# A change to a kernel

A Trainium2 kernel in raw Bass. Each change is traced through the code before it is run; then its result is given, and at the end why.

## The inputs

From the reference program:

~~~python
D_MODEL = 1024
BATCH = 1
SEQ = 256
DEPTH = 2
GMLP_GROUPS = 8
GMLP_GROUP_DIM = 64
GMLP_WIDTH = GMLP_GROUPS * GMLP_GROUP_DIM
CHUNK = 128
MLA_HEADS = 8
QK_NOPE_DIM = 64
QK_ROPE_DIM = 32
V_HEAD_DIM = 64
Q_LORA_RANK = 384
KV_LORA_RANK = 256
QK_HEAD_DIM = QK_NOPE_DIM + QK_ROPE_DIM
MLA_WIDTH = MLA_HEADS * V_HEAD_DIM
ROPE_THETA = 10000.0
Q_BLOCK = 128
IN_SPLITS = (
    GMLP_WIDTH,
    2 * GMLP_WIDTH,
    2 * GMLP_WIDTH + Q_LORA_RANK,
    2 * GMLP_WIDTH + Q_LORA_RANK + KV_LORA_RANK,
    2 * GMLP_WIDTH + Q_LORA_RANK + KV_LORA_RANK + QK_ROPE_DIM,
    2 * GMLP_WIDTH + Q_LORA_RANK + KV_LORA_RANK + QK_ROPE_DIM + D_MODEL,
)
IN_TOTAL = 2 * GMLP_WIDTH + Q_LORA_RANK + KV_LORA_RANK + QK_ROPE_DIM + 2 * D_MODEL
DENSE_FF = 2752
N_EXPERTS = 8
TOP_K = 2
EXPERT_FF = 3584
MOE_BLOCK = 128
N_DENSE = (DEPTH + 1) // 2
N_MOE = DEPTH // 2
EPS = 1e-6
kernel_name = "hybrid_gmlp_mla_moe_block"
_drawn_inputs = setup_inputs
def setup_inputs(seed: int = 0) -> dict:
    key = jax.random.key(seed)
    ks = iter(jax.random.split(key, 32))
    L, D = DEPTH, D_MODEL
    def nrm(shape, scale):
        return jax.random.normal(next(ks), shape, jnp.float32) * scale
    return {
        "x": nrm((BATCH, SEQ, D), 1.0),
        "c": nrm((BATCH, D), 1.0),
        "positions": jnp.broadcast_to(jnp.arange(SEQ, dtype=jnp.int32)[None, :], (BATCH, SEQ)),
        "ada_w": nrm((L, D, 6 * D), D ** -0.5),
        "ada_b": nrm((L, 6 * D), 0.02),
        "norm_mix_pre": 1.0 + nrm((L, D), 0.05),
        "norm_mix_post": 1.0 + nrm((L, D), 0.05),
        "norm_ffn_pre": 1.0 + nrm((L, D), 0.05),
        "norm_ffn_post": 1.0 + nrm((L, D), 0.05),
        "w_in": nrm((L, D, IN_TOTAL), D ** -0.5),
        "gmlp_ln_g": 1.0 + nrm((L, GMLP_WIDTH), 0.05),
        "gmlp_ln_b": nrm((L, GMLP_WIDTH), 0.02),
        "gmlp_ws": nrm((L, GMLP_GROUPS, CHUNK, CHUNK), CHUNK ** -0.5),
        "gmlp_bs": 1.0 + nrm((L, GMLP_GROUPS, CHUNK), 0.02),
        "mla_q_norm": 1.0 + nrm((L, Q_LORA_RANK), 0.05),
        "mla_w_uq": nrm((L, Q_LORA_RANK, MLA_HEADS * QK_HEAD_DIM), Q_LORA_RANK ** -0.5),
        "mla_kv_norm": 1.0 + nrm((L, KV_LORA_RANK), 0.05),
        "mla_w_ukv": nrm((L, KV_LORA_RANK, MLA_HEADS * (QK_NOPE_DIM + V_HEAD_DIM)), KV_LORA_RANK ** -0.5),
        "w_branch_a": nrm((L, GMLP_WIDTH, D), GMLP_WIDTH ** -0.5),
        "w_branch_b": nrm((L, MLA_WIDTH, D), MLA_WIDTH ** -0.5),
        "w_out": nrm((L, D, D), D ** -0.5),
        "ffn_w_gate": nrm((N_DENSE, D, DENSE_FF), D ** -0.5),
        "ffn_w_up": nrm((N_DENSE, D, DENSE_FF), D ** -0.5),
        "ffn_w_down": nrm((N_DENSE, DENSE_FF, D), DENSE_FF ** -0.5),
        "moe_router": nrm((N_MOE, D, N_EXPERTS), D ** -0.5),
        "moe_router_bias": nrm((N_MOE, N_EXPERTS), 0.01),
        "moe_w1": nrm((N_MOE, N_EXPERTS, D, EXPERT_FF), D ** -0.5),
        "moe_w3": nrm((N_MOE, N_EXPERTS, D, EXPERT_FF), D ** -0.5),
        "moe_w2": nrm((N_MOE, N_EXPERTS, EXPERT_FF, D), EXPERT_FF ** -0.5),
    }
def setup_inputs(seed=0):
    import zlib
    import numpy as np
    out = dict(_drawn_inputs(seed))
    spreads = {}
    factors = {'mla_q_norm': 5.888, 'gmlp_ln_b': 2.67}
    for name, (base, spread) in spreads.items():
        noise = np.random.default_rng([zlib.crc32(name.encode()), seed]).standard_normal(out[name].shape)
        drawn = base * np.exp(spread * noise) if base else spread * noise
        out[name] = __import__('jax').numpy.asarray(drawn.astype(out[name].dtype))
    for name, factor in factors.items():
        out[name] = (out[name] * factor).astype(out[name].dtype)
    return out
~~~

## The kernel

This version passes the check below. Parts that the changes do not touch are left out, as marked.

~~~python
import itertools
from contextlib import ExitStack
import numpy as np
import concourse.bass as bass
from concourse import mybir
P = 128
D = 1024
SEQ = 256
T = SEQ // P
K = D // P
L = 2
GROUPS, GDIM = 8, 64
# ... lines 13 to 23 left out
FF_TILES = [(g, c) for g, w in enumerate(FF_SIZES) for c in range((w + P - 1) // P)]
# ... lines 25 to 31 left out
GRP = 512
NG = FF_EXP // GRP
SPARE = 4
ITEMS = EXPERTS + SPARE
CH = 2048
# ... lines 37 to 70 left out
UNIT_AT = {u: i for i, u in enumerate(UNIT_ORDER)}
def mixer_chunks(l):
# ... lines 73 to 83 left out
    for name in GATE_ORDER:
        out.append((name, "w_" + name[:2], (l, int(name[2])), CH))
    out += [(f"wo{j}", "w_o", (l, j), CH) for j in range(4)]
    return [((f"m{l}." + n), t, i, e) for n, t, i, e in out]
def ffn_chunks():
    out = []
    for j, w in enumerate(FF_SIZES):
        at = FF_SIZES[:j].count(w)
        for kind in ("fg", "fu"):
# ... lines 93 to 97 left out
CHUNK = {name: s for s, (name, _, _, _) in enumerate(WEIGHTS)}
# ... lines 99 to 106 left out
def stream():
    out = [("first", 0, k) for k in range(K)]
    for s in range(PLAIN, NW):
        for a, (_, _, at) in enumerate(ADA_AT):
            if s in at:
                out.append(("ada", a, at.index(s)))
        out.append(("w", s, 0))
    return out
STREAM = stream()
RAW_OF = {(kind, n, q): r for r, (kind, n, q) in enumerate(STREAM)}
# ... lines 117 to 123 left out
def raw_ring():
    out, free, fills, last = [], [(0, slot) for slot in FIRST_PLACES], [0] * PLACES, [None] * PLACES
    turn = {slot: k for k, slot in enumerate(FIRST_PLACES)}
# ... lines 127 to 129 left out
    def take(r, slot, full):
        free.append((r + (1 if r < NR and STREAM[r][0] != "w" else HELD), slot))
        out.append((slot, full, fills[full], last[slot]))
        last[slot] = r
    for r in range(NR + ITEMS * PER_ITEM):
# ... lines 135 to 137 left out
        for z in range(2 if in_pair(r) else 1):
            if c + z in JOINS:
                free.append((-1, JOINS[c + z]))
# ... lines 141 to 154 left out
LAST_IN = [max(r for r, (s, *_) in enumerate(RING) if s == slot) for slot in range(PLACES)]
GATES = [(l, v) for l, v in ADA if v in (G_M, G_F)]
def spot(kind, g, half=1):
    if kind == "w2":
        c = 6 * (g + 1) + 4 + half
    else:
        c = 6 * g + (0 if kind == "w1" else 2) + half
    return c if c < 4 else c - 2
def item_order():
    out = []
    for g in range(NG):
        out += [(spot(kind, g, h), kind, g, h) for kind in ("w1", "w3") for h in range(2)]
        if g:
            out += [(spot("w2", g - 1, h), "w2", g - 1, h) for h in range(2)]
    return out
LAST = [(PER_ITEM - 2 + h, "w2", NG - 1, h) for h in range(2)]
# ... lines 171 to 174 left out
UNITS_ALL = EXPERTS * NG
SMALL_ITEMS = (0,) + tuple(range(LARGE, EXPERTS))
# ... lines 177 to 179 left out
def units():
    out, at = [], [0, 0]
    for n in range(UNITS_ALL):
        small = n in SMALL_AT
        item, g = divmod(at[small], NG)
        out.append(((SMALL_ITEMS if small else LARGE_ITEMS)[item], g))
        at[small] += 1
    return out
UNITS = units()
FIRST = {i: UNITS.index((i, 0)) for i in range(EXPERTS)}
FINAL = {i: UNITS.index((i, NG - 1)) for i in range(EXPERTS)}
END = EXPERTS - 1
SMALL = [i in SMALL_ITEMS for i, _ in UNITS]
N_LARGE = [SMALL[:n].count(False) for n in range(UNITS_ALL + 1)]
N_SMALL = [SMALL[:n].count(True) for n in range(UNITS_ALL + 1)]
PREPS = (0, 1, 5, 2, 6, 3, 7, 4)
PREP_OF = {i: p for p, i in enumerate(PREPS)}
PREP_AT = {i: (n, n + 1, n + 2, n + 3) for i, n in {1: 2, 5: 5, 2: 10, 6: 18, 3: 23, 7: 30, 4: 35}.items()}
SELECT_AT, ROWS_AT = ({at[z]: i for i, at in PREP_AT.items()} for z in range(2))
TURN_AT = {at[2 + h]: (i, h) for i, at in PREP_AT.items() for h in range(2)}
FINISH = sorted((i for i in range(EXPERTS) if i != END), key=FINAL.get)
FINISHED = {i: f + 1 for f, i in enumerate(FINISH)}
FINISH_AT = {FINAL[i] + 2: i for i in FINISH}
CLEAR_AT = PREP_AT[END][1] + 1
ROWS_OUT = {}
for _n in range(UNITS_ALL):
    if _n in FINISH_AT:
        ROWS_OUT[FINISH_AT[_n]] = 16 * (len(ROWS_OUT) + 1)
    if _n == CLEAR_AT:
        ROWS_OUT[END] = 16 * (len(ROWS_OUT) + 1)
ALL_ROWS = max(ROWS_OUT.values())
def same_kind_before(order, i):
# ... lines 212 to 221 stand in the diff
SPLIT_CHUNKS = [c for c in range(ITEMS * PER_ITEM) if c not in PLAIN_CHUNKS]
SPLIT_NO = {c: z for z, c in enumerate(SPLIT_CHUNKS)}
Y_BANK = (3, 5)
X_FIRST = (4, 7, 4, 7)
X_BANK = (1, 3)
CQ_BANK, KR_BANK, V_BANK, U_BANK = (0, 5), (1, 6), (2, 3), (4, 7)
FG_BANK, FU_BANK = (0, 1), (2, 7)
R_BANK = (0, 5)
GATHER_BANK = (7, 6, 1, 2)
QT_BANK, KT_BANK = (1, 2, 3, 4), (5, 6, 0, 1)
S_BANK = {0: 2, 2: 3, 3: 4, 1: 5, 4: 0, 5: 1}
PT_BANK = {0: 2, 2: 3, 3: 4, 1: 5, 4: 4, 5: 5}
BR_BANK = (0, 1, 2, 4)
GATE_BANK = {("a", 0): (6, 7), ("b", 0): (3, 7), ("a", 1): (6, 4), ("b", 1): (3, 7)}
MERGED_BANK = ((4, 6), (0, 7))
AB_BANK = ((5, 0), (1, 2))
def build(nc, A, out):
    with ExitStack() as ctx:
        def sb(name, shape, dt=f32):
            return ctx.enter_context(nc.sbuf_tensor(name, shape, dt))
        def sem(name):
            return ctx.enter_context(nc.semaphore(name))
        def place():
            return -(-nc.sbuf_base // 32) * 32
        raw_at = place()
# ... lines 247 to 252 left out
        r3 = sb("r3", [P, T * D])
# ... lines 254 to 259 left out
        gate_m = sb("gate_m", [P, D])
# ... lines 261 to 272 left out
        before = sb("before", [P, P])
# ... lines 274 to 302 left out
        ps = ctx.enter_context(nc.psum_tensor("ps", [P, 8, 512], f32))
# ... lines 304 to 311 left out
        qk = r3[:, 0:NQ].rearrange("p (t h d) -> p t h d", t=T, h=HEADS + 1)
        k_tok = r4[:, 0:T * HEADS * QKD].rearrange("p (t h d) -> p t h d", t=T, h=HEADS)
        pT = r3[:, 0:4 * 512].rearrange("p (u s) -> p u s", u=4)
        lat = r4[:, 0:T * LATC * P].rearrange("p (t d) -> p t d", t=T)
        S = r4[:, :].rearrange("p (u s) -> p u s", u=4)
        v_tok = r5[:, :].rearrange("p (t d) -> p t d", t=T)
        qT = r6[0:QKD, 0:HEADS * SEQ].rearrange("p (h s) -> p h s", h=HEADS)
        kT = r6[0:QKD, HEADS * SEQ:2 * HEADS * SEQ].rearrange("p (h s) -> p h s", h=HEADS)
        ln_g, ln_b = r6[:, HEADS * SEQ:HEADS * SEQ + GW], r6[:, HEADS * SEQ + GW:HEADS * SEQ + 2 * GW]
        merged = r6[:, HEADS * SEQ:2 * HEADS * SEQ].rearrange("p (t d) -> p t d", t=T)
        y_exp = r6[:, 0:T * D].rearrange("p (t d) -> p t d", t=T)
        xn = r6[:, T * D:2 * T * D].rearrange("p (t d) -> p t d", t=T)
        o_sb = xn
        x_rows = cbc
        ws = r7[:, :].rearrange("p (g t) -> p g t", g=GROUPS)
        gate_f = r7
        c_row = r7[0:1, :]
        x_scaled = r7[:, :].rearrange("p (t d) -> p t d", t=T)
        early = [r4[:, 320:320 + 2 * (QR + KVR + ROPE)], r3[:, 0:2 * GW], r6[:, 0:1344], r3[:, 1024:1024 + 2 * GW],
                 r6[:, 1344:2688], r5[:, 0:2 * GW], r6[:, 2688:4032], gate_m[:, 0:2 * GW]]
        diag = r4[:, 4 * 512 - T * P:].rearrange("p (t s) -> p t s", t=T)
        slots_i, eidx_i = r4[:, 0:P].bitcast(i32), r4[:, P:P + EXPERTS].bitcast(i32)
        tok_i = r4[:, P + EXPERTS:P + EXPERTS + T].bitcast(i32)
        ang = r4[:, 2 * P:2 * P + T * HALF].rearrange("p (t d) -> p t d", t=T)
        hs = [(r2 if g == NG - 1 else r3)[:, at:at + GRP] for g in range(NG)
# ... lines 337 to 342 stand in the diff
        y_rows = {False: r5[:, :], True: gate_m[:, 0:GRP]}
        no_rows = r3[:, 1536:1536 + GRP]
        half_rows_y = rows_y.rearrange("r (q d) -> (r q) d", q=2)
        E = EXPERTS
        def routing_tiles():
            at = [0]
            def tile(*shape):
                n = int(np.prod(shape))
                v = r4[:, 1024 + at[0]:1024 + at[0] + n]
                at[0] += n
                return v.rearrange("p (a b) -> p a b", a=shape[0]) if len(shape) == 2 else (
                    v.rearrange("p (a b c) -> p a b c", a=shape[0], b=shape[1]) if len(shape) == 3 else v)
            ex, sel, lg, rank = tile(T, E), tile(T, E), tile(T, E), tile(T, E)
            wra, wrb = tile(K, E), tile(K, E)
            at[0] += K * E
            bw, base = tile(E), tile(E)
            cmp, eq = tile(T, E, E), tile(T, E, E)
            second, ov, orank, ee, one, w3 = tile(1), tile(E), tile(E), tile(E, E), tile(SPARE, E), tile(T, SPARE, E)
            which = ee[:, 0:SPARE, :]
            info_f = tile(ITEMS + 1)
            slot_x, gate_x, over = tile(T, E), tile(T, E), tile(T, E)
            cnt, order, capx, perm = tile(E), tile(E), tile(E), tile(E, E)
            which_choice, choice_tab = tile(T, E, E), tile(T, E)
            return (ex, sel, lg, rank, wra, wrb, bw, base, cmp, eq, second, ov, orank, ee, one, w3, which, info_f, slot_x, gate_x,
                    over, cnt, order, capx, perm, which_choice, choice_tab)
# ... lines 368 to 372 left out
        def hT_small(n):
            return b_whole[0][:, 6:8, 0:P] if n == UNITS_ALL - 1 else b_whole[0][:, 4:6, 0:P]
# ... lines 375 to 429 left out
        used = sem("used")
# ... lines 431 to 455 left out
        m_gt, m_gtc, m_silu, m_hb, m_t, m_hh, m_h = (sem(n) for n in ("m_gt", "m_gtc", "m_silu", "m_hb", "m_t", "m_hh", "m_h"))
# ... lines 457 to 463 left out
        m_sm = sem("m_sm")
# ... lines 465 to 471 left out
        def _(sp):
# ... lines 473 to 499 left out
            for r, (kind, n, q) in enumerate(STREAM):
# ... lines 501 to 508 left out
                if kind == "first":
                    src, e = A["w_first"][q], CH
                elif kind == "ada":
                    l, v = ADA[n]
                    src, e = A["w_ada"][l, v, q], CH
                else:
                    _, t, (a, b), e = WEIGHTS[n]
                    src = A[t][a, b]
                sp.dma_start(raw_of(r, e), src).then_inc(raw_full[RING[r][0]], 16)
                if kind == "first":
                    early_load(q)
            def moe_load(r, kind, e, g, half):
                paired = in_pair(r)
                if paired and half:
                    return
                at = slice(0, 2 * CH) if paired else slice(half * CH, (half + 1) * CH)
                slot_free(r)
                if paired:
                    slot_free(r + 1)
                src = A["moe_" + kind]
                src = src[e, g, :, at] if isinstance(e, int) else \
                    src[bass.ds(e, 1), g, :, at].rearrange("e p n -> p (e n)")
                sp.dma_start(pair_of(r) if paired else raw_of(r), src).then_inc(raw_full[RING[r][1]], 16)
            expert = {0: 0}
            def unit_loads(n, kinds):
                for kind in kinds:
                    i, g = UNITS[n]
                    for half in range(2):
                        moe_load(NR + unit_chunk(n, kind, half), kind, expert[i], g, half)
# ... lines 538 to 551 stand in the diff
                    at = slice(half * 512, (half + 1) * 512)
                    sp.dma_start(out[0, t * P:(t + 1) * P, at], o_sb[:, t, at]).then_inc(out_done, 16)
            sp.wait_ge(route_ready, 1)
            spare = sp.value_load(info[0:1, ITEMS:ITEMS + 1], min_val=0, max_val=SPARE)
            store(0)
            with sp.If(spare > 0):
                for i in range(EXPERTS, ITEMS):
                    with sp.If(spare > i - EXPERTS):
                        item_loads(i, sp.value_load(info[0:1, i:i + 1], min_val=0, max_val=EXPERTS - 1))
                store(1)
                sp.wait_ge(out_done, 128)
            sp.wait_ge(out_done, 64)
        @block.gpsimd
        def _(pool):
            def load_ws(l):
                pool.dma_start(r7[:, :], A["ws"][l]).then_inc(ws_in, 16)
            def load_ln(l):
                pool.dma_start(ln_g, A["ln_g"][l:l + 1].to_broadcast([P, GW])).then_inc(ln_in, 16)
                pool.dma_start(ln_b, A["ln_b"][l:l + 1].to_broadcast([P, GW])).then_inc(ln_in, 16)
            def spread_gate(g, dst, s):
                pool.wait_ge(gv_ready, g + 1)
                pool.dma_start(gate_rows[g], gv[:, g, :]).then_inc(gate_out, 16)
                pool.wait_ge(gate_out, 16 * (g + 1))
                pool.dma_start(dst[:, :], gate_rows[g:g + 1].rearrange("o p k -> o (p k)").to_broadcast([P, D])).then_inc(s, 16)
            def mask_ws(l):
# ... lines 577 to 627 left out
            for dst, quarter in ((cosT, 0.25), (sinT, 0.0)):
# ... lines 629 to 632 left out
                for c, src in ((C1, ang[:, :, :]), (C2, r), (C3, r)):
                    link(pool.tensor_scalar(turn, dst[:, :, :], -c, None, ALU.mult))
                    link(pool.tensor_tensor(r, src, turn, ALU.add))
# ... lines 636 to 644 left out
            spread_gate(0, gate_m, gate_m_in)
# ... lines 646 to 648 left out
            spread_gate(2, gate_m, gate_m_in)
# ... lines 650 to 658 left out
            (ex, sel, lg, rank, wra, wrb, bw, base, cmp, eq, second, ov, orank, ee, one, w3, which, info_f, slot_x, gate_x,
# ... lines 660 to 696 left out
            for n in range(UNITS_ALL):
# ... lines 698 to 709 left out
            for t in range(T):
                for c, dst in enumerate((y_exp[:, t, :], y_second[t][:, :])):
# ... lines 712 to 716 left out
        def _(act):
# ... lines 718 to 731 left out
            def moe_hi(*chunks):
                for c in chunks:
                    if c in SPLIT_NO:
                        r, s = NR + c, split_at(c)
                        wait_full(act, r)
                        act.wait_ge(used, split_used(s - NHIGH))
                        act.activation(high_of(s), raw_of(r), ACT.Copy).then_inc(hi_done, 1)
            def item_hi(i, lo_c, hi_c):
                moe_hi(*range(i * PER_ITEM + lo_c, i * PER_ITEM + hi_c))
# ... lines 741 to 754 left out
            def square_half(src, half, acc):
                act.activation(scratch_m[:, half, :], src, ACT.Square, scale=D ** -0.5, accum_out=acc[:, half:half + 1]).then_inc(sq_done, 1)
# ... lines 757 to 806 left out
            for half in range(2):
                act.wait_ge(c_full, half + 1)
                act.activation(cbc[:, half * 512:(half + 1) * 512], ps[:, V_BANK[half], :], ACT.Silu).then_inc(cact_ready, 1)
# ... lines 810 to 931 left out
            def ffn():
# ... lines 933 to 941 left out
                for j, w in enumerate(FF_SIZES):
# ... lines 943 to 947 left out
                    for t in range(T):
                        act.activation(ff_rows(j, t), ps[:, FG_BANK[t], 0:w], ACT.Silu).then_inc(silu_done, 1)
# ... lines 950 to 982 left out
                p, small = PREP_OF[i], i in SMALL_ITEMS
                act.wait_ge(m_gath, 2 * p + h + 1)
                owner = {6: 0, 7: 5}.get(i)
                if owner is not None:
                    act.wait_ge(used, NW + last_up_chunk(owner) + 1)
                elif small:
                    wait_emptied(act, LAST_IN[HIDDEN_AT])
                if not small and i > 1:
                    act.wait_ge(m_x, 2 * (i - 1))
                for kk in range(4):
                    k = 4 * h + kk
                    m = act.activation(x_small(i)[:, k, :] if small else x_staged[:, k, :],
                                       ps[:, 3, kk * P:kk * P + (HALF_CAP if small else P)], ACT.Identity,
                                       scale=AB[:, 3, 0, k:k + 1], bias=AB[:, 3, 1, k:k + 1])
                m.then_inc(m_xf, 1)
            def rows_hi(i, h):
                act.wait_ge(m_xf, 2 * PREP_OF[i] + h - 1)
                owner = {3: 1, 4: 2}.get(i)
                if owner is not None:
                    act.wait_ge(used, NW + last_up_chunk(owner) + 1)
                else:
                    act.wait_ge(used, NW + max(LAST_IN[TURNED_AT:]) - NR + 1)
                k = slice(4 * h, 4 * h + 4)
                act.activation(x_pair(i)[0][:, k, :], x_staged[:, k, :], ACT.Copy).then_inc(m_xh, 1)
            def hidden_hi(n):
                act.wait_ge(m_t, n + 1)
                act.activation(bTh[:, 0:4, 0:P], ps[:, 2, :].rearrange("p (c s) -> p c s", c=4), ACT.Copy).then_inc(m_hh, 1)
            def small_silu(n):
                act.activation(h_small, ps[:, 0, 0:GRP // 2], ACT.Silu).then_inc(m_silu, 1)
            def small_turned(n):
                act.wait_ge(m_t, n + 1)
                act.activation(hT_small(n), ps[:, 2, 0:GRP // 2].rearrange("p (c s) -> p c s", c=2), ACT.Copy).then_inc(m_h, 1)
            def weighted_y(i):
                small, before_ = i in SMALL_ITEMS, same_kind_before(FINISH, i)
                act.wait_ge(used, NW + unit_chunk(FINAL[i], "w2", 1) + 1)
                if before_ is not None:
                    act.wait_ge(rows_out, ROWS_OUT[before_])
                if small:
                    act.activation(y_rows[True], ps[:, 6, :], ACT.Identity, scale=held[:, i, 2:3]).then_inc(m_yc, 1)
                else:
                    act.activation(y_rows[False].rearrange("p (c s) -> p c s", c=2), ps[:, 4:6, :], ACT.Identity,
                                   scale=held[:, i, 2:3]).then_inc(m_yc, 1)
            def up_done(n, kind):
                act.wait_ge(used, NW + unit_chunk(n, kind, 1) + 1)
            def unit(n):
                i, g = UNITS[n]
                b = max(6 * n - 2, 0)
                if n:
                    moe_hi(b + 2)
                else:
                    moe_hi(3, 4)
                if n in FINISH_AT:
                    weighted_y(FINISH_AT[n])
# ... lines 1036 to 1049 stand in the diff
                if n in TURN_AT:
                    rows_scaled(*TURN_AT[n])
                moe_hi(after if n else 5)
                if n in TURN_AT and TURN_AT[n][0] in LARGE_ITEMS:
                    rows_hi(*TURN_AT[n])
                if n == UNITS_ALL - 1:
                    small_turned(n)
                if n:
                    moe_hi(after + 1)
            def spare_x(i, h):
                act.wait_ge(m_xf, i * 2 + h - 1)
                act.activation(hTh[:, 4 * h:4 * h + 4, 0:P],
                               r3[:, 512 * h:512 * h + 512].rearrange("p (k s) -> p k s", k=4), ACT.Copy).then_inc(m_xh, 1)
            def spare_hidden_hi(i, g):
                act.wait_ge(m_t, i * NG + g + 1)
                act.activation(bTh[:, hslots(g), 0:P], ps[:, 6, :].rearrange("p (c s) -> p c s", c=4), ACT.Copy).then_inc(m_hh, 1)
            def spare_item(i):
                for h in range(2):
                    spare_x(i, h)
                item_hi(i, 0, 2)
                at = [2]
                def upto_c(c):
                    item_hi(i, at[0], c + 1)
                    at[0] = max(at[0], c + 1)
                for g in range(NG):
                    c = spot("w1", g)
                    upto_c(min(c + 2, PER_ITEM - 1))
                    act.wait_ge(used, i * PER_ITEM + (NW + c + 1))
                    act.activation(hs[g], ps[:, g % 2, :], ACT.Silu).then_inc(m_silu, 1)
# ... lines 1079 to 1101 left out
            for n in range(UNITS_ALL):
# ... lines 1103 to 1123 left out
        def _(dve):
# ... lines 1125 to 1189 left out
            def upto(name, ahead=2):
                while done[0] < min(CHUNK[name] + ahead + 1, NW):
                    s = done[0]
                    for a, (_, _, at) in enumerate(ADA_AT):
# ... lines 1194 to 1203 left out
            def mean_square(src, scratch, at, width):
                return dve.scalar_tensor_tensor(scratch, src, 1.0 / width, src, ALU.mult, ALU.mult, accum_out=ms[:, at:at + 1])
# ... lines 1206 to 1313 left out
            def mixer(l):
# ... lines 1315 to 1446 left out
                if l == 0:
                    turnover(0, "m0.wo3", gate_m, gate_m_in, 0)
            def ffn():
# ... lines 1450 to 1456 left out
                for j, w in enumerate(FF_SIZES):
# ... lines 1458 to 1472 left out
            (ex, sel, lg, rank, wra, wrb, bw, base, cmp, eq, second, ov, orank, ee, one, w3, which, info_f, slot_x, gate_x,
# ... lines 1474 to 1501 left out
            mixed(2, 0, "m1.wo3", gate_m)
# ... lines 1503 to 1507 left out
            mixed(2, 1, "m1.wo3", gate_m)
# ... lines 1509 to 1566 left out
            def spare_experts():
# ... lines 1568 to 1571 left out
                for t in range(T):
                    m = dve.scalar_tensor_tensor(w3[:, t], over[:, t, :].unsqueeze(1).to_broadcast([P, SPARE, E]), 1.0 - HALF_CAP,
                                                 one, ALU.add, ALU.mult)
                link(m)
                for t in range(T):
                    m = dve.scalar_tensor_tensor(w3[:, t, 1, 0:1], second, -float(P), w3[:, t, 1, 0:1], ALU.mult, ALU.add)
                link(m)
            def spare_tables():
                link(dve.reduce_sum(pos_tab[:, :, E:ITEMS], w3, AX))
                link(dve.tensor_scalar(pos_tab[:, :, E:ITEMS], pos_tab[:, :, E:ITEMS], -1.0, None, ALU.add))
                for t in range(T):
                    m = dve.tensor_tensor(w3[:, t], gate_x[:, t, :].unsqueeze(1).to_broadcast([P, SPARE, E]), one, ALU.mult)
                link(m)
                link(dve.reduce_sum(gate_tab[:, :, E:ITEMS], w3, AX))
# ... lines 1586 to 1630 left out
                dve.wait_ge(m_gath, i * 2 + h + 1)
                for kk in range(4):
                    k = 4 * h + kk
                    m = dve.tensor_scalar(r3[:, k * P:(k + 1) * P], ps[:, 6 if h else 7, kk * P:(kk + 1) * P],
                                          AB[:, 3, 0, k:k + 1], AB[:, 3, 1, k:k + 1], ALU.mult, ALU.add)
                m.then_inc(m_xf, 1)
            def rows_lo(i, h):
                dve.wait_ge(m_xh, 2 * (i - 1) + h + 1)
                k = slice(4 * h, 4 * h + 4)
                high, low = x_pair(i)
                dve.tensor_tensor(low[:, k, :], x_staged[:, k, :], high[:, k, :].bitcast(f32), ALU.subtract).then_inc(m_x, 1)
            def spare_x(i, h):
                dve.wait_ge(m_xh, 2 * len(LARGE_ITEMS) + 2 * (i - EXPERTS) + h + 1)
                dve.tensor_tensor(hTl[:, 4 * h:4 * h + 4, 0:P], r3[:, 512 * h:512 * h + 512].rearrange("p (k s) -> p k s", k=4),
                                  hTh[:, 4 * h:4 * h + 4, 0:P].bitcast(f32), ALU.subtract).then_inc(m_x, 1)
            def hidden(n):
                dve.wait_ge(m_silu, n + 1)
                dve.wait_ge(used, NW + unit_chunk(n, "w3", 1) + 1)
                dve.tensor_tensor(h_large, h_large, ps[:, 1, :], ALU.mult).then_inc(m_hb, 1)
            def hidden_lo(n):
                dve.wait_ge(m_hh, N_LARGE[n + 1])
                if N_LARGE[n] == 0:
                    wait_emptied(dve, LAST_IN[HIDDEN_AT])
                dve.tensor_tensor(bTl[:, 0:4, 0:P], ps[:, 2, :].rearrange("p (c s) -> p c s", c=4),
                                  bTh[:, 0:4, 0:P].bitcast(f32), ALU.subtract).then_inc(m_h, 1)
            def small_hidden(n):
                dve.wait_ge(m_silu, n + 1)
                dve.wait_ge(used, NW + unit_chunk(n, "w3", 1) + 1)
                dve.tensor_tensor(h_small, h_small, ps[:, 1, 0:GRP // 2], ALU.mult).then_inc(m_sm, 1)
            def spare_hidden(i, g):
                a = hs[g]
                dve.wait_ge(m_silu, i * NG + g + 1)
                dve.wait_ge(used, i * PER_ITEM + (NW + spot("w3", g) + 1))
                dve.tensor_tensor(a, a, ps[:, 2 + g % 2, :], ALU.mult).then_inc(m_hb, 1)
            def spare_hidden_lo(i, g):
                dve.wait_ge(m_hh, N_LARGE[UNITS_ALL] + (i - EXPERTS) * NG + g + 1)
                dve.tensor_tensor(bTl[:, hslots(g), 0:P], ps[:, 6, :].rearrange("p (c s) -> p c s", c=4),
                                  bTh[:, hslots(g), 0:P].bitcast(f32), ALU.subtract).then_inc(m_h, 1)
            def add_y(i, q, bank=7):
                ya = y_exp[:, q // 2, (q % 2) * 512:(q % 2 + 1) * 512]
                if q == 0 and i >= EXPERTS:
                    dve.wait_ge(m_acc, (i - (EXPERTS - 1)) * 4)
                dve.wait_ge(m_sc, (i - (EXPERTS - 1)) * 4 + q + 1)
                dve.tensor_tensor(ya, ya, ps[:, bank, :], ALU.add).then_inc(m_acc, 1)
            def written_rows():
                for t in range(T):
                    m = dve.tensor_scalar(lg[:, t, :], over[:, t, :], HALF_CAP - 0.5, None, ALU.is_lt)
                link(m)
                for t in range(T):
                    for c in range(K_TOP):
                        at = slice(K_TOP * t + c, K_TOP * t + c + 1)
                        link(dve.scalar_tensor_tensor(ex[:, t, :], rank[:, t, :], float(c), lg[:, t, :], ALU.is_equal, ALU.mult,
                                                      accum_out=there[:, at]))
                        m = dve.tensor_scalar(place_of[:, at], vals[:, t, 0:1], float((c - K_TOP) * SEQ), None, ALU.add)
                link(m)
                for j in range(T * K_TOP):
                    m = dve.tensor_scalar(final_row[:, j:j + 1], there[:, j:j + 1], place_of[:, j:j + 1], float(K_TOP * SEQ),
                                          ALU.mult, ALU.add)
                m.then_inc(rows_marked, 1)
            TABLES = {0: expert_ranks, 44: overflow, 45: spare_ranks, 46: spare_experts, 47: spare_tables, 48: written_rows}
            def first_x():
                for h in range(2):
                    dve.wait_ge(m_gath, h + 1)
                    for k in (4 * h, 4 * h + 1):
                        m = dve.tensor_scalar(x_small(0)[:, k, :], ps[:, GATHER_BANK[k // 2], (k % 2) * P:(k % 2) * P + HALF_CAP],
                                              AB[:, 3, 0, k:k + 1], AB[:, 3, 1, k:k + 1], ALU.mult, ALU.add)
                    m.then_inc(x0_dve, 1)
                counted()
                link(dve.tensor_copy(pg[:, :], slot_x[:, :, 0]))
                dve.wait_ge(small_ready, 2)
                for t in range(T):
                    m = one_hot(t, 1.0, True, 512)
                m.then_inc(first_hot, 1)
                gates()
                dve.tensor_scalar(vals[:, :, 3], rank[:, :, 0], float(SEQ), None, ALU.mult)
                dve.tensor_copy(vals[:, :, 2], gate_x[:, :, 0]).then_inc(v_loop, 1)
                dve.wait_ge(v_loop, 1)
            def unit(n):
                i, g = UNITS[n]
                b = max(6 * n - 2, 0)
                after = b + 6 if n else 4
                if n:
                    moe_lo(b + 2)
# ... lines 1714 to 1728 stand in the diff
                if n in TURN_AT and TURN_AT[n][0] in LARGE_ITEMS:
                    rows_lo(*TURN_AT[n])
                if n in SELECT_AT:
                    select(SELECT_AT[n])
            def spare_item(i):
                dve.wait_ge(m_gt, i - (EXPERTS - 1))
                spare_select(i)
                for h in range(2):
                    spare_gathered(i, h)
                    spare_x(i, h)
                item_lo(i, 0, 2)
                at = [2]
                def upto_c(c):
                    item_lo(i, at[0], c + 1)
                    at[0] = max(at[0], c + 1)
                for g in range(NG):
                    upto_c(spot("w1", g) + 2)
                    if g:
                        spare_hidden_lo(i, g - 1)
                    upto_c(spot("w3", g) + 2)
                    spare_hidden(i, g)
                upto_c(PER_ITEM - 2)
                spare_hidden_lo(i, NG - 1)
                upto_c(PER_ITEM - 1)
            def drain(i):
# ... lines 1754 to 1772 left out
            for n in range(UNITS_ALL):
# ... lines 1774 to 1806 left out
        def _(pe):
# ... lines 1808 to 1895 left out
            def mixer(l):
# ... lines 1897 to 1990 left out
                def scores(u):
                    t, heads = (0, range(4 * u, 4 * u + 4)) if u < 2 else (1, (2 * u - 4, 2 * u - 3))
                    keys = (t + 1) * P
                    for n, h in enumerate(heads):
# ... lines 1995 to 2190 left out
            def count(bank, dst, tiles):
                for n, (lhs, t) in enumerate(tiles):
# ... lines 2193 to 2268 left out
            def small_up(n, kind):
                i, g = UNITS[n]
                for half in range(2):
                    if kind == "w1" and g == 0 and i:
                        pe.wait_ge(m_xf, 2 * PREP_OF[i] + half - 1)
                    w = whole_part(unit_chunk(n, kind, half))
                    for kk in range(4):
                        k = 4 * half + kk
                        if kind == "w1" and n == 0 and k % 2 == 0:
                            pe.wait_ge(x0_act if k % 4 else x0_dve, half + 1)
                        m = beside(0 if kind == "w1" else 1, GRP // 2, x_small(i)[:, k, :], w, kk * GRP, k == 0, k == K - 1)
                    m.then_inc(used, 1)
            def unit_up(n, kind):
                i, g = UNITS[n]
                if SMALL[n]:
                    return small_up(n, kind)
                xh, xl = x_pair(i)
                bank = 0 if kind == "w1" else 1
                for half in range(2):
                    if kind == "w1" and g == 0:
                        pe.wait_ge(m_x, 2 * (i - 1) + half + 1)
                    wh, wl = moe_part(unit_chunk(n, kind, half))
                    for kk in range(4):
                        k = 4 * half + kk
                        w = slice(kk * GRP, (kk + 1) * GRP)
                        m = three(ps[:, bank, :], xh[:, k, :], xl[:, k, :], wh[:, w], wl[:, w], k == 0, k == K - 1)
                    m.then_inc(used, 1)
            def unit_turn(n):
                if SMALL[n]:
# ... lines 2298 to 2304 stand in the diff
            def unit_down(n, turn_next=False):
                i, g = UNITS[n]
                small = SMALL[n]
                if g == 0:
                    before_ = same_kind_before(FINISH + [END], i)
                    if before_ is not None:
                        pe.wait_ge(m_yc, FINISHED[before_])
                    elif not small:
                        pe.wait_ge(idx_ready, 3)
                pe.wait_ge(m_h, n + 1)
                if small:
                    for half in range(2):
                        w = whole_part(unit_chunk(n, "w2", half))
                        for cc in range(2):
                            m = beside(6, GRP, hT_small(n)[:, cc, half * HALF_CAP:(half + 1) * HALF_CAP], w, cc * D,
                                       g == 0 and half == 0 and cc == 0, g == NG - 1 and half == 1 and cc == 1)
                        m.then_inc(used, 1)
                        if turn_next and half == 0:
                            unit_turn(n + 1)
                    return
                for half in range(2):
                    wh, wl = moe_part(unit_chunk(n, "w2", half))
                    for cc, q in itertools.product(range(2), range(2)):
                        c = 2 * half + cc
                        w = slice(cc * D + q * 512, cc * D + (q + 1) * 512)
                        first, final = g == 0 and c == 0, g == NG - 1 and c == 3
                        m = three(ps[:, 4 + q, :], bTh[:, c, 0:P], bTl[:, c, 0:P], wh[:, w], wl[:, w], first, final)
                    m.then_inc(used, 1)
                    if turn_next and half == 0:
# ... lines 2334 to 2342 stand in the diff
                    slot_rows(0)
                if n in ROWS_AT:
                    slot_rows(ROWS_AT[n])
                if n in TURN_AT:
                    turn_rows(*TURN_AT[n])
                if (i, g) == (END, 3):
                    pe.wait_ge(m_xf, 2 * EXPERTS - 2)
# ... lines 2350 to 2355 stand in the diff
                if n:
                    unit_down(n - 1, turn_next=n == UNITS_ALL - 1)
            def spare_item(i):
                def up(kind, g):
                    for half in range(2):
                        if kind == "w1" and g == 0:
                            pe.wait_ge(m_x, 2 * len(LARGE_ITEMS) + 2 * (i - EXPERTS) + half + 1)
                        wh, wl = part(i, spot(kind, g, half))
                        for kk in range(4):
                            k = 4 * half + kk
                            w = slice(kk * GRP, (kk + 1) * GRP)
                            m = three(ps[:, (0 if kind == "w1" else 2) + g % 2, :], hTh[:, k, 0:P], hTl[:, k, 0:P],
                                      wh[:, w], wl[:, w], k == 0, k == K - 1)
                        m.then_inc(used, 1)
                pe.wait_ge(m_pos, i + 1)
                pe.wait_ge(m_acc, (i - (EXPERTS - 1)) * 4)
                gather(i, 0)
                gather(i, 1, 6)
                for g in range(NG):
                    up("w1", g)
                    if g:
                        spare_turn(i, g - 1)
                    if g == 3:
                        for t in range(T):
                            m = pe.transpose(ps[:, 7, t * P:(t + 1) * P], r4[:, 256 + t * P:256 + (t + 1) * P], ident[:, :])
                        m.then_inc(m_gt, 1)
                    up("w3", g)
                    if g:
                        spare_down(i, g - 1, turn_next=g == NG - 1)
            def spare_turn(i, g):
                pe.wait_ge(m_hb, N_LARGE[UNITS_ALL] + (i - EXPERTS) * NG + g + 1)
# ... lines 2387 to 2389 left out
            def spare_down(i, g, turn_next=False, last=False):
                pe.wait_ge(m_h, i * NG + g + 1)
                for half in range(2):
                    wh, wl = part(i, PER_ITEM - 2 + half if g == NG - 1 else spot("w2", g, half))
# ... lines 2394 to 2427 left out
            for n in range(UNITS_ALL):
                unit(n)
            unit_down(UNITS_ALL - 1)
# ... lines 2431 to 2451 left out
def lay_out(i):
# ... lines 2453 to 2469 left out
    up = lambda w: np.ascontiguousarray(
        w[0].reshape(EXPERTS, 2, 4, P, NG, GRP).transpose(0, 4, 3, 1, 2, 5)).reshape(EXPERTS, NG, P, 2 * CH)
# ... lines 2472 to 2506 left out
~~~

## The check

Each version is built for the chip and then run in the instruction-level simulator with its race detector on. The run must end, and the outputs must be finite and agree with the reference within bounds. A version can fail by a data race, a semaphore race, a deadlock, NaN or inf, wrong values, a read of memory that it has not written, or a refusal by the build. The simulator fills memory that was never written with NaN and refuses most reads of bytes that still belong to an earlier tile. The race detector takes semaphore waits and drains, with what follows from them, as order. Queue order serves between TensorE's matmuls and transposes, except in the row-tile case below; on another engine it does not order a compute instruction's write after an earlier compute instruction's read, whatever the distance. It also counts as data races, when nothing orders them, two engines on one PSUM bank and 32-partition quadrant, reads included; two matmuls from different row tiles of one tiling mode into one bank and quadrant; and two Pool instructions in which different Q7 cores both read or both write the same 16 partitions, the cores being counted from each operand's start partition. A wait on an engine's compute instruction covers its earlier compute instructions. Most reads of SBUF or PSUM bytes last written under another tensor's name are refused, padding included.

## Change 1, to the kernel above

~~~diff
--- before.py
+++ after.py
@@ -212,10 +212,24 @@
     j = order.index(i)
     kin = [o for o in order[:j] if (o in SMALL_ITEMS) == (i in SMALL_ITEMS)]
     return kin[-1] if kin else None
+DEFER_FROM = 9
+DEFER = [DEFER_FROM <= n < UNITS_ALL - 1 and SMALL[n] and not SMALL[n - 1] and not SMALL[n + 1] for n in range(UNITS_ALL)]
+AFTER_DEFER = [n > 0 and DEFER[n - 1] for n in range(UNITS_ALL)]
+def product_order():
+    out = []
+    for n in range(UNITS_ALL):
+        if not AFTER_DEFER[n]:
+            out.append((n, "w1"))
+        out.append((n, "w3"))
+        if DEFER[n]:
+            out.append((n + 1, "w1"))
+        if n:
+            out.append((n - 1, "w2"))
+    return out + [(UNITS_ALL - 1, "w2")]
+PRODUCTS = product_order()
+CHUNK_AT = {product: 2 * z for z, product in enumerate(PRODUCTS)}
 def unit_chunk(n, kind, half):
-    if kind == "w2":
-        n += 1
-    return max(6 * n - 2, 0) + {"w1": 0, "w3": 2, "w2": 4 if n < UNITS_ALL else 0}[kind] + half
+    return CHUNK_AT[n, kind] + half
 def last_up_chunk(i):
     return unit_chunk(FINAL[i], "w3", 1)
 PLAIN_CHUNKS = {unit_chunk(n, kind, half) for n in range(UNITS_ALL) if SMALL[n] for kind in ("w1", "w3", "w2") for half in range(2)}
@@ -337,6 +351,9 @@
               for at in [0 if g == NG - 1 else 1024 + GRP * (g % 2)]]
         h_large = r3[:, 1024:1024 + GRP]
         h_small = r3[:, 1024:1024 + GRP // 2]
+        h_beside = gate_m[:, GRP:GRP + GRP // 2]
+        def small_h(n):
+            return h_beside if DEFER[n] else h_small
         slots_s = r4[:, 768:768 + P]
         y_second = (cbc, gate_m)
         x_staged = r3[:, 0:K * P].rearrange("p (k s) -> p k s", k=K)
@@ -538,14 +555,12 @@
             def item_loads(i, e):
                 for c, kind, g, half in item_order() + LAST:
                     moe_load(NR + i * PER_ITEM + c, kind, e, g, half)
-            for n, (i, g) in enumerate(UNITS):
-                if g == 0 and i:
+            for n, kind in PRODUCTS:
+                i, g = UNITS[n]
+                if g == 0 and i and kind == "w1":
                     sp.wait_ge(experts_ready, 1)
                     expert[i] = sp.value_load(info[0:1, i:i + 1], min_val=0, max_val=EXPERTS - 1)
-                unit_loads(n, ("w1", "w3"))
-                if n:
-                    unit_loads(n - 1, ("w2",))
-            unit_loads(UNITS_ALL - 1, ("w2",))
+                unit_loads(n, (kind,))
             def store(n):
                 for i, (t, half) in enumerate(((1, 0), (1, 1), (0, 0), (0, 1))):
                     sp.wait_ge(o_done, 4 * n + i + 1)
@@ -1036,14 +1051,18 @@
                 if n:
                     moe_hi(b + 3)
                     moe_hi(b + 4)
-                    (small_turned if SMALL[n - 1] else hidden_hi)(n - 1)
-                    moe_hi(b + 5)
+                    if not DEFER[n]:
+                        (small_turned if SMALL[n - 1] else hidden_hi)(n - 1)
+                        moe_hi(b + 5)
                 after = b + 6 if n else 4
                 up_done(n, "w1")
                 if SMALL[n]:
                     small_silu(n)
                 else:
                     act.activation(h_large, ps[:, 0, :], ACT.Silu).then_inc(m_silu, 1)
+                if DEFER[n]:
+                    moe_hi(b + 5)
+                    hidden_hi(n - 1)
                 if (i, g) == (END, 3):
                     act.wait_ge(m_gt, 1)
                     act.activation(r4[:, 512:512 + SEQ], ps[:, 3, 0:SEQ], ACT.Copy).then_inc(m_gtc, 1)
@@ -1714,15 +1733,19 @@
                 moe_lo(b + 3)
                 if n:
                     moe_lo(b + 4)
-                    if not SMALL[n - 1]:
+                    if not SMALL[n - 1] and not DEFER[n]:
                         hidden_lo(n - 1)
                     moe_lo(b + 5)
+                if DEFER[n]:
+                    small_hidden(n)
+                    hidden_lo(n - 1)
                 if n == 1:
                     rows(0)
                 if n in ROWS_AT:
                     rows(ROWS_AT[n])
                 moe_lo(after)
-                (small_hidden if SMALL[n] else hidden)(n)
+                if not DEFER[n]:
+                    (small_hidden if SMALL[n] else hidden)(n)
                 moe_lo(after + 1)
                 if n in TABLES:
                     TABLES[n]()
@@ -2298,7 +2321,7 @@
                     pe.wait_ge(m_sm, N_SMALL[n + 1])
                 else:
                     pe.wait_ge(m_hb, N_LARGE[n + 1])
-                src = h_small if SMALL[n] else h_large
+                src = small_h(n) if SMALL[n] else h_large
                 for c in range(2 if SMALL[n] else 4):
                     m = pe.transpose(ps[:, 2, c * P:(c + 1) * P], src[:, c * P:(c + 1) * P], ident[:, :])
                 m.then_inc(m_t, 1)
@@ -2334,9 +2357,15 @@
                         unit_turn(n + 1)
             def unit(n):
                 i, g = UNITS[n]
-                if n:
+                if n and not AFTER_DEFER[n]:
                     pe.wait_ge(m_silu, n)
-                unit_up(n, "w1")
+                if AFTER_DEFER[n]:
+                    unit_down(n - 2)
+                else:
+                    unit_up(n, "w1")
+                if DEFER[n]:
+                    pe.wait_ge(m_hb, N_LARGE[n])
+                    unit_up(n, "w3")
                 if n:
                     unit_turn(n - 1)
                 if n == 1:
@@ -2350,6 +2379,10 @@
                     for t in range(T):
                         m = pe.transpose(ps[:, 3, t * P:(t + 1) * P], r4[:, 256 + t * P:256 + (t + 1) * P], ident[:, :])
                     m.then_inc(m_gt, 1)
+                if DEFER[n]:
+                    pe.wait_ge(m_silu, n + 1)
+                    unit_up(n + 1, "w1")
+                    return
                 unit_up(n, "w3")
                 if n == 1:
                     pe.wait_ge(ov_ready, 1)
~~~

### Trace

1. The hunks, in order.
- Constants: new `DEFER_FROM`, `DEFER`, `AFTER_DEFER`, `PRODUCTS`, `CHUNK_AT`. `unit_chunk` now looks chunks up in issue order.
- Buffers: new `h_beside = gate_m[:, GRP:GRP + GRP // 2]` (columns 512:768) and `small_h(n)`.
- SP: loads follow `PRODUCTS`, and the expert register is read at w1.
- ACT `unit`: for `DEFER[n]`, `hidden_hi(n - 1)` moves after `small_silu(n)`, as does `moe_hi(b + 5)`.
- DVE `unit`: for `DEFER[n]`, `small_hidden(n)` comes before `hidden_lo(n - 1)`, both earlier than the table work.
- PE `unit_turn`: the source becomes `small_h(n)`.
- PE `unit`, first part: w1 is skipped after a deferral, `unit_down(n - 2)` takes its place, and a deferred unit waits `m_hb` and runs w3 before the turn.
- PE `unit`, second part: a deferred unit waits `m_silu >= n + 1`, runs w1 of n+1 and returns.

2. Does any deferred unit exist? `SMALL_AT` is left out. `FF_EXP // GRP` gives NG = 3584/512 = 7, so `UNITS_ALL` is 56. The owners `{6: 0, 7: 5}` (small) and `{3: 1, 4: 2}` (large) put 0, 5, 6, 7 in the small set and 1 to 4 in the large set, 28 units each. Item 1 is prepared at units 2 to 5 and item 5 at 5 to 8, so both kinds run interleaved after that. A small unit between two large ones at n >= 9 is what the change is built for. The exact list cannot be formed, but an empty one would need the two kinds never to alternate singly, and 28 large units over roughly the last 50 make that unlikely.

3. Chunk order. Take a deferred n with both neighbours not deferred, and b = 6n-2. `product_order` gives w1(n) at b, w3(n) at b+2, w1(n+1) at b+4, w2(n-1) at b+6; then w3(n+1) at b+8 and w2(n) at b+10. PE issues w1(n), w3(n), w1(n+1) in unit n, then `unit_down(n - 1)`, turn n, w3(n+1), `unit_down(n)` in unit n+1. The two orders agree. At the start, w1(0), w3(0), w1(1), w3(1), w2(0) have chunks 0, 2, 4, 6, 8, as the old formula gave. The last pair, w2(55), is at 6*56-2 = 334, also as before. SP issues in the same order. This closes.

4. Could the new order deadlock? In deferred n, PE waits `pe.wait_ge(m_hb, N_LARGE[n])`, which `hidden(n-1)` raises in DVE unit n-1 after w3(n-1). PE then runs w3(n) and turns n-1 (`m_t` = n). ACT does silu(n) after w1(n), then `hidden_hi(n-1)`. DVE `small_hidden(n)` needs silu(n) and w3(n), then `hidden_lo(n-1)` needs `m_hh`. PE w1(n+1) needs silu(n) and chunks b+4 and b+5, whose high parts precede `hidden_hi` on ACT and whose low parts precede `small_hidden` on DVE. In unit n+1, `unit_down(n-1)` needs `m_h` = n. No cycle shows in the printed lines; the depth of the split slots (`NHIGH`) is left out.

5. PSUM banks in the new order. Bank 0: w1(n+1) follows `m_silu >= n + 1`, so silu(n) has read it. Bank 1: w3(n) follows `m_hb` of n-1, so `hidden(n-1)` has read it; w3(n+1) follows turn n, which waits `m_sm`, so `small_hidden(n)` has read it. Bank 2: turn n follows `unit_down(n-1)`, whose `m_h` wait covers both readers of turn n-1. These close.

6. Who writes `h_beside`? The turn reads `src = small_h(n) if SMALL[n] else h_large`, which is `gate_m[:, 512:768]` for a deferred n. The writers are `act.activation(h_small, ps[:, 0, 0:GRP // 2], ACT.Silu)` in `small_silu` and `dve.tensor_tensor(h_small, h_small, ps[:, 1, 0:GRP // 2], ALU.mult)` in `small_hidden`. Neither definition is in the diff; both still name `h_small = r3[:, 1024:1024 + GRP // 2]`. No printed line of the expert units writes columns 512:768 of `gate_m`: `y_rows[True]` covers only 0:512. The transposes therefore read old `gate_m` contents, which `spread_gate` filled with finite gate values. The bytes belong to `gate_m` under its own name, so on the printed lines this is a wrong value, not an unwritten read.

7. What does writing `h_small` in a deferred unit hit? `h_large = r3[:, 1024:1024 + GRP]` spans 1024:1536 and `h_small` spans 1024:1280, so 256 columns are shared. Unit n-1 is large by the definition of `DEFER`, and its product lies in `h_large` until PE turns it.
Before the change, ACT ran `hidden_hi(n - 1)`, whose `act.wait_ge(m_t, n)` orders the turn of n-1 ahead of silu(n). Now in deferred n ACT does `up_done(n, "w1")`, then `small_silu(n)`, and only later `hidden_hi(n - 1)`.
The wait in `up_done` is on `used` for w1(n). On PE the order is w1(n), the `m_hb` wait, w3(n), `unit_turn(n - 1)`. The transposes come after the increment ACT waits on, so nothing orders them before ACT's write.

8. Can another wait supply that order? The waits ACT meets earlier in unit n are `moe_hi`'s on a full raw slot and on `used`, and those in `weighted_y` on `used` for w2 of an already finished item and on `rows_out`. None can cover the turn of n-1, which follows w3(n) on PE. In the other direction, PE does not wait for silu(n) before that turn: its `m_silu >= n + 1` wait stands after the turn. So ACT's write of r3 1024:1280 and PE's reads of the same bytes are unordered on every schedule.

9. The same bytes on DVE. `hidden(n-1)` reads and writes `h_large` in DVE unit n-1 and signals `m_hb`; PE takes that wait only after w1(n). w1(n) is a plain chunk with no low part, so it does not follow `hidden(n-1)` either, and silu(n) races with it too. Then `small_hidden(n)`, now ahead of `hidden_lo(n - 1)`, waits only `m_silu` and `used` for w3(n), neither of which follows the turn on PE; it is a second unordered write against the transposes. The Trainium skill's architecture page says engines run in parallel and synchronise only through semaphores, so no implicit order remains.

10. Ranking. Step 6 gives wrong values, but later: turn n comes in unit n+1 and its effect shows only in the outputs. Step 7's race occurs in the first deferred unit, between ACT's Silu into `h_small` and the still pending `h_large` of the unit before. It is structural, and the detector should report it first. The forecast is a data race on `r3`; the remaining doubt is the unseen `SMALL_AT` and the possibility that wrong values are what is reported.

Verdict before the run: it fails with a data race (chance of passing: 3 in 100).

### Result

The version failed with a data race.

~~~text
RaceCondition: Single-core race (core 0)
WRITE(r3) without proper synchronization with prior op READ(r3) which is PE instruction #2946, but this WRITE is only synchronized with PE instructions through #2929.
Prior Instruction I-10296 :  PE Matmult wait:S[m_hb]>=2 out=[dt.float32@ps_set+1024:[[4096, 128], [1, 128]]] in=[dt.float32@ident_set:[[128, 128], [1, 128]], dt.float32@r3_set+1024:[[2048, 128], [1, 128]]] start_tensor_calc=True stop_tensor_calc=True is_transpose=True tile_size=(128, 128) tile_position=(0, 0) 
Current Instruction I-2799 : ACT Activation wait:S[used]>=145 out=[dt.float32@r3_set+1024:[[2048, 128], [1, 256]]] in=[dt.float32@ps_set:[[4096, 128], [1, 256]], 0, 1, 0] func=ActivationFunctionType.Silu  update:S[m_silu]++1
~~~

## Trying a fix

Step 7 found it: ACT's Silu (`used` >= 145), ordered only through PE #2929, writes `r3` from 1024, 256 wide, with nothing ordering it after PE #2946 (`m_hb` >= 2), which transposes `h_large`. Step 6's missing redirection causes it; step 9's DVE write shares it. Both writers must name `small_h(n)`.

~~~diff
--- before.py
+++ after.py
@@ -1024,5 +1024,5 @@
                 act.activation(bTh[:, 0:4, 0:P], ps[:, 2, :].rearrange("p (c s) -> p c s", c=4), ACT.Copy).then_inc(m_hh, 1)
             def small_silu(n):
-                act.activation(h_small, ps[:, 0, 0:GRP // 2], ACT.Silu).then_inc(m_silu, 1)
+                act.activation(small_h(n), ps[:, 0, 0:GRP // 2], ACT.Silu).then_inc(m_silu, 1)
             def small_turned(n):
                 act.wait_ge(m_t, n + 1)
@@ -1676,5 +1676,5 @@
                 dve.wait_ge(m_silu, n + 1)
                 dve.wait_ge(used, NW + unit_chunk(n, "w3", 1) + 1)
-                dve.tensor_tensor(h_small, h_small, ps[:, 1, 0:GRP // 2], ALU.mult).then_inc(m_sm, 1)
+                dve.tensor_tensor(small_h(n), small_h(n), ps[:, 1, 0:GRP // 2], ALU.mult).then_inc(m_sm, 1)
             def spare_hidden(i, g):
                 a = hs[g]
~~~

A deferred product now lives in `gate_m` columns 512:768, apart from the pending `h_large`, and the turn reads those same columns. ACT's `small_turned` wait on `m_t` separates successive uses, and `y_rows[True]` stays in columns 0:512. No buffer or count is added. The remaining risks are a left-out user of the upper half of `gate_m`, and a slot or semaphore order upset by the new chunk order; neither shows in the printed lines. Chance of passing: 85 in 100.

The patched version passed the check.

The pass confirms that, with both writers on `small_h(n)`, no race, deadlock or wrong value is left in the simulator; the patched version was not run on a chip. It cures the fault, adds no wait and keeps the whole deferral. The two edits were run only together, so neither is proven alone. No printed writer of a deferred product still names `h_small`, and the left-out users of `gate_m` raised no fault.

## Why change 1 failed

The deciding rule, from the Trainium skill's architecture page, is that engines synchronise only through semaphores. Before the change, the `m_t` wait in `hidden_hi(n - 1)` stood ahead of the Silu and kept it off the pending `h_large`. That page calls unsynced concurrent access to the same memory a real hazard, so a chip could transpose overwritten columns and give wrong values (not run).

The trace in hindsight. Steps 7 and 8 decided it, and both hold: the wait that protected the bytes had moved behind the write, and no other wait took its place.

The result settles step 2's doubt, which rested on the left-out `SMALL_AT`: a deferred unit exists.

As for step 9's "silu(n) races with it too", the message names only the PE read, so the run does not confirm that extra pair. Its DVE write and step 6's wrong transpose source are real on the printed lines; the patched version has neither, because both functions use `small_h(n)`. Step 4 left the depth of the split slots open with `NHIGH`; the pass shows no deadlock there.

To carry over. When a change moves a wait past a write, check whether that wait was what kept the write off a buffer still to be read. When it introduces a substitute buffer, check that every writer, not only the reader, uses the new name.
